# A change to a kernel

A Trainium2 kernel in raw Bass. Each change is traced through the code before it is run; then its result is given, and at the end why.

## The inputs

From the reference program:

~~~python
D_MODEL = 1024
BATCH = 1
SEQ = 256
DEPTH = 2
N_MIXERS = 2
SB_HEADS = 16
SB_HEAD_DIM = D_MODEL // SB_HEADS
SB_BLOCK = 128
RET_HEADS = 4
RET_QK_DIM = D_MODEL // RET_HEADS
RET_V_DIM = 2 * D_MODEL // RET_HEADS
RET_CHUNK = 128
ROPE_BASE = 10000.0
MLP_HIDDEN = 4 * D_MODEL
RMS_EPS = 1e-6
GN_EPS = 1e-6
N_SB_LAYERS = (DEPTH + N_MIXERS - 1) // N_MIXERS
N_RET_LAYERS = DEPTH // N_MIXERS
F32 = jnp.float32
DEPTH_2 = 1
N_META = 16
BLOCK = 128
PAD = BLOCK - N_META
EPS = 1e-6
NEG_INF = -1e30
H_A = 8
DK_A = 128
DV_A = 128
CONV_K = 4
CHUNK = 64
H_B = 8
DH_B = 128
FORGET_BIAS = 2.0
N_KEYS = 128
N_EXPERTS = N_KEYS * N_KEYS
H_P = 8
D_QP = 256
TOPK = 16
PEER_BLOCK = 256
A_QK = H_A * DK_A
A_V = H_A * DV_A
B_W = H_B * DH_B
BRANCH_W = A_V
CONV_CH = 2 * A_QK + A_V
IN_SIZES = (CONV_CH, A_V, H_A, H_A, 3 * B_W, H_B, 2 * D_MODEL)
IN_COLS = 2 * A_QK + 2 * A_V + 2 * H_A + 3 * B_W + H_B + 2 * D_MODEL
_drawn_inputs = setup_inputs
def setup_inputs(seed=0):
    out = dict(first_inputs(seed))
    for name, value in second_inputs(seed + 1).items():
        if name != "x":
            out[name + "_2"] = value
    return out
def setup_inputs(seed=0):
    import zlib
    import numpy as np
    out = dict(_drawn_inputs(seed))
    spreads = {}
    factors = {'norm_mix_2': 4.606,
     'o_norm_a_2': 8.0,
     'q_norm_b_2': 8.0,
     'k_norm_b_2': 8.0,
     'f_bias_2': 4.861,
     'norm_ffn_2': 8.0,
     'peer_wq_2': 4.04,
     'peer_sub_keys_2': 3.98,
     'expert_u_2': 4.446,
     'expert_v_2': 4.003}
    for name, (base, spread) in spreads.items():
        noise = np.random.default_rng([zlib.crc32(name.encode()), seed]).standard_normal(out[name].shape)
        drawn = base * np.exp(spread * noise) if base else spread * noise
        out[name] = jnp.asarray(drawn.astype(out[name].dtype))
    for name, factor in factors.items():
        out[name] = (out[name] * factor).astype(out[name].dtype)
    return out
~~~

## The kernel

This version passes the check below. Parts that the changes do not touch are left out, as marked.

~~~python
from contextlib import ExitStack
import numpy as np
import concourse.bass as bass
from concourse import mybir
F32 = mybir.dt.float32
F32R = mybir.dt.float32r
I32 = mybir.dt.int32
U32 = mybir.dt.uint32
ALU = mybir.AluOpType
ACT = mybir.ActivationFunctionType
AX = mybir.AxisListType.X
P = 128
D = 1024
KD = D // P
S = 256
NT = S // P
META = 16
SM = META + S
# ... lines 19 to 21 left out
H2, DH = 8, 128
HG = 4
# ... lines 24 to 29 left out
SLOTS = 2
# ... lines 31 to 33 left out
UNITS = PEER_H * NT
# ... lines 35 to 38 left out
LN_EXP = "natural_log_exp_and_others"
TILES = [(0, META), (META, P), (META + P, P)]
# ... lines 41 to 56 left out
    at = np.cumsum([0, CONV_CH, D, H2, H2, CONV_CH, H2, 2 * D])
# ... lines 58 to 72 left out
    where, at = {}, 0
# ... lines 74 to 83 left out
    before = (p < f)
# ... lines 85 to 120 left out
class Signal:
    def __init__(self, nc, name):
        self.sem, self.start, self.total = nc.alloc_semaphore(name), {}, 0
    def plan(self, stage, n):
        self.start[stage] = self.total
        self.total += n
    def at(self, stage, k):
        return self.start[stage] + k
class Steps:
    def __init__(self, nc, name):
        self.sem, self.n = nc.alloc_semaphore(name), 0
    def of(self, ins):
        ins.then_inc(self.sem, 1)
        self.n += 1
        return ins
class Dense:
    def __init__(self, name, first, n):
        self.name, self.first, self.n = name, first, n
# ... lines 139 to 152 left out
BETWEEN_FILLS = range(40, 48)
BRANCH_FILLS = range(48, 56)
# ... lines 155 to 158 left out
class Program:
# ... lines 160 to 164 left out
    def place(self, name, shape, dt=F32):
        n = 4 * int(np.prod(shape[1:]))
        t = self.nc.alloc_sbuf_tensor_at(name, shape, dt, offset=self.top)
        self.top += (n + 31) // 32 * 32
        self.most = max(self.most, self.top)
        return t
    def place_constants(self, group):
        t = self.place("sb_" + group, [P, self.ins["constants_" + group].shape[1]])
        for name, (rows, at, n) in self.where[group].items():
            self.C[name] = t[0:rows, at:at + n]
        return t
    def memory(self):
        nc = self.nc
        self.top = self.most = (nc.sbuf_base + 63) // 32 * 32
        self.C = {}
        self.psum = nc.alloc_psum_tensor("banks", [P, 8 * BANK], F32)
# ... lines 181 to 247 left out
        for old, new in (("dkb", "dM"), ("dgam", "dB")):
# ... lines 249 to 254 left out
            kept = self.place(old, [P, HG, SM])
            self.top = max(self.top, end)
            self.d_kb, self.d_gam = (kept, None) if old == "dkb" else (self.d_kb, kept)
        at = self.top
# ... lines 259 to 263 left out
        self.d_last = self.place("dlast", [P, HG, 3])
        self.d_attn = self.place("dattn", [P, 2, HG * P])
        self.d_ktail = self.place("dkt", [P, 3, HG * P])
        self.d_bv = self.place("dbv", [P, 3, HG * P])
# ... lines 268 to 277 stand in the diff
        self.branch = [[self.place(f"branch_{n}0", [P, KD, S], F32R) for n in ("hi", "lo")]]
        self.top = max(self.top, after_sq, after_delta)
        at = self.top
        self.branch.append([self.place(f"branch_{n}1", [P, KD, SM], F32R) for n in ("hi", "lo")])
        self.top = at
        self.fa_qkv = self.place("fa_qkv", [P, 3 * H2, SM])
        self.y[0], self.y[1] = self.place("gates_a", [P, KD, S]), self.y[0]
        self.top = before_mixer
        self.t_peer = self.place_constants("peer")
        self.tokens = self.place("tokens", [P, NT, D])
        self.scores = self.place("key_scores", [P, NT, 2 * PEER_H * KEYS])
# ... lines 289 to 316 left out
    def signals(self):
# ... lines 318 to 331 left out
        self.v_step, self.a_step, self.g_step = (Steps(nc, n + "_step") for n in ("vector", "scalar", "gpsimd"))
        self.st, at = {}, 0
# ... lines 334 to 337 left out
        self.cols_done_v, self.cols_done_a = s("cols_made_by_vector"), s("cols_made_by_scalar")
# ... lines 339 to 354 left out
        for signal, names in ((self.diag_v, ("sb", "ret", "mixer")), (self.diag_a, ("sb", "ret", "mixer"))):
# ... lines 356 to 360 left out
        self.gained, self.gained_squared = nc.alloc_semaphore("rows_gained"), nc.alloc_semaphore("halves_squared")
        self.mixer_sums, self.final_sums = nc.alloc_semaphore("mixer_sums"), nc.alloc_semaphore("final_sums")
        self.h_normed, self.tokens_ready = nc.alloc_semaphore("h_normed"), nc.alloc_semaphore("tokens_ready")
        for name, n_v, n_a in SQUARES:
            self.squared_v.plan(name, n_v)
            self.squared_a.plan(name, n_a)
        for name, n in ROOTS:
            self.rooted.plan(name, n)
        self.turned, self.turned_hi, self.turned_lo = s("pieces_turned"), s("pieces_hi_made"), s("pieces_lo_made")
        for name, n in TURNED:
            for signal in (self.turned, self.turned_hi, self.turned_lo):
                signal.plan(name, n)
        self.sb_put_q, self.sb_put_k = nc.alloc_semaphore("sb_q_put"), nc.alloc_semaphore("sb_k_put")
        (self.sb_log, self.sb_kept, self.sb_capped, self.sb_out_hi) = (
            nc.alloc_semaphore("sb_" + n) for n in ("log_made", "kept", "capped", "out_hi"))
        self.attention = {n: s("attention_" + n) for n in (
            "scores", "moved", "bounded", "exp", "shifted", "differences", "sums", "weights", "values", "outputs")}
        for n, signal in self.attention.items():
            signal.plan("sb", SB_H // 2)
# ... lines 380 to 386 stand in the diff
         self.lam_cum, self.lam_eg, self.lam_tail, self.lam_ready, self.tok_turned, self.tok_ready) = (
            nc.alloc_semaphore(n) for n in (
                "small_hi", "small_lo", "small_rows", "lam_exp_b", "lam_exp_a", "lam_y", "lam_soft", "lam_cum", "lam_eg",
                "lam_tail", "lam_ready", "tok_turned", "tok_ready"))
        self.conv_silu = nc.alloc_semaphore("conv_silu")
        self.conv_moved = nc.alloc_semaphore("conv_padded")
        self.rms_sq, self.rms_sums, self.rms_read, self.rms_ready, self.rms_rows, self.rms_scaled = (
            s(n) for n in ("rms_squares", "rms_sums", "rms_read", "rms_roots", "rms_rows", "rms_scaled"))
        for name, n, parts in (("conv", 2, 2), ("outs", 3, 4)):
            for signal in (self.rms_sq, self.rms_sums, self.rms_read, self.rms_ready):
                signal.plan(name, n)
            self.rms_rows.plan(name, parts * n)
            self.rms_scaled.plan(name, parts * n)
        names = {"rows": 3, "rows_used": 3, "gam": 3, "prod": 3, "prod_used": 3, "turn": 3, "turn_used": 3, "masked": 3, "attn": 2,
                 "back": 3, "A": 3, "eye": 3, "T0": 2, "T0_pool": 1, "B": 15, "M": 15, "M1": 15, "Z": 15, "T": 15, "ks": 2,
                 "rhs": 2, "pv": 3, "vn": 3, "sp": 2, "po": 2, "state": 2, "out": 2}
# ... lines 403 to 407 left out
        self.z_gated = nc.alloc_semaphore("z_gated")
        self.fa_turned, self.fa_gain = nc.alloc_semaphore("fa_v_turned"), nc.alloc_semaphore("fa_gain")
        self.fa_v_put = nc.alloc_semaphore("fa_v_put")
        self.branch_hi = nc.alloc_semaphore("branch_hi_made")
        self.branch_lo = nc.alloc_semaphore("branch_lo_made")
# ... lines 413 to 416 left out
        (self.indexed, self.neg_top, self.gate_exp, self.dots, self.gelu, self.coefs, self.diags, self.added, self.final) = (
            nc.alloc_semaphore(n) for n in ("indices", "neg_top", "gate_exp", "dots", "gelu", "coefs", "diagonals", "rows_added",
                                            "h_final"))
    def attended(self, step, stage, n):
        return self.attention[step].sem, self.attention[step].at(stage, n)
    def bank(self, b, width=BANK):
        return self.psum[:, b * BANK:b * BANK + width]
    def banks(self, first, n, width=BANK):
# ... lines 425 to 431 left out
    def scalar_split(self, b):
        if b >= N_BLOCKS:
            return
        n = BLK // PARTS
        self.act.wait_ge(self.block_full[b % SLOTS], 16 * (b // SLOTS + 1))
        if b >= SLOTS:
            self.act.wait_ge(self.blocks_read, b - SLOTS + 1)
        for p in range(PARTS):
            f = slice(p * n, (p + 1) * n)
            self.act.activation(self.w_hi[b % SLOTS][:, f], self.raw[b % SLOTS][:, f], ACT.Copy).then_inc(self.hi_made, 1)
# ... lines 442 to 460 left out
        pe, st = self.pe, self.st[name]
# ... lines 462 to 483 left out
    def tensor_rows(self, name, n_k, x, turned=None, ready=None):
        pe, st, halves = self.pe, self.st[name], HALVES[name]
        per_half = n_k // ROWS_K
        for u in range(halves):
            for kb in range(per_half):
                b = st.first + u * per_half + kb
                last = u == halves - 1 and kb == per_half - 1
                if last and turned:
                    pe.wait_ge(self.rows_done.sem, self.rows_done.at(name, NT * u))
                    for k in range(KD // 2):
                        for t in range(NT):
                            tr = self.turn_h(turned, k, t)
                        tr.then_inc(self.turned.sem, 1)
                pe.wait_ge(self.lo_made, PARTS * (b + 1))
                if ready and u == 0:
                    pe.wait_ge(*ready(kb))
                w = [y[b % SLOTS][:, :].rearrange("p (k n) -> p k n", k=ROWS_K) for y in (self.w_hi, self.w_lo)]
                for t in range(NT):
                    if kb == 0 and u >= 2:
                        pe.wait_ge(self.rows_done.sem, self.rows_done.at(name, NT * (u - 2) + t + 1))
                    for k in range(ROWS_K):
                        kk = kb * ROWS_K + k
                        mm = self.product(self.rows_bank(name, u, t), [y[:, kk, t * P:(t + 1) * P] for y in x],
                                          [y[:, k, :] for y in w], kk == 0, kk == n_k - 1)
                    if kb == per_half - 1 and t == 0:
                        mm.then_inc(self.tile0.sem, 1)
                mm.then_inc(self.blocks_read, 1)
        if turned:
            for t in range(NT):
                pe.wait_ge(self.rows_done.sem, self.rows_done.at(name, NT * (halves - 1) + t + 1))
                for k in range(KD // 2, KD):
                    if t == 0:
                        pe.wait_ge(self.turned_lo.sem, self.turned_lo.at(turned, k - 3))
                    tr = self.turn_h(turned, k, t)
                    if t == NT - 1:
                        tr.then_inc(self.turned.sem, 1)
    def tensor_turn_first(self, name, turned):
        self.pe.wait_ge(self.rows_done.sem, self.rows_done.at(name, NT))
        for k in range(KD // 2):
            for t in range(NT):
                tr = self.turn_h(turned, k, t)
            tr.then_inc(self.turned.sem, 1)
    def tensor_turn_rest(self, name, turned):
        pe = self.pe
        for t in range(NT):
            pe.wait_ge(self.rows_done.sem, self.rows_done.at(name, NT + t + 1))
            for k in range(KD // 2, KD):
                if t == 0:
                    pe.wait_ge(self.turned_lo.sem, self.turned_lo.at(turned, k - 3))
                tr = self.turn_h(turned, k, t)
# ... lines 534 to 542 left out
        st = self.st[name]
# ... lines 544 to 550 left out
        st, halves = self.st[name], HALVES[name]
# ... lines 552 to 594 left out
        st = self.st[name]
# ... lines 596 to 601 left out
        st = self.st[name]
# ... lines 603 to 631 left out
        self.dve.tensor_scalar(self.diag_root[0][:, :], self.C["ident"][:, :], roots[:, 0:1], None, ALU.mult).then_inc(self.diag_v.sem, 1)
    def scalar_diag(self, name, roots):
        self.act.wait_ge(self.rooted.sem, self.rooted.at(name, 2))
        self.act.activation(self.diag_root[1][:, :], self.C["ident"][:, :], ACT.Copy, scale=roots[:, 1:2]).then_inc(self.diag_a.sem, 1)
# ... lines 636 to 638 left out
    def tensor_turn(self, name, rows, pieces):
        for k in range(pieces):
            if k >= 8:
                self.pe.wait_ge(self.turned_lo.sem, self.turned_lo.at(name, k - 7))
            for ap, n, c in rows:
                tr = self.pe.transpose(self.bank(k % 8)[:, c:c + n], ap[:, k * P:(k + 1) * P], self.C["ident"][0:n, 0:n])
# ... lines 645 to 725 left out
        mm.then_inc(self.attention["scores"].sem, 1)
# ... lines 727 to 736 left out
        mm.then_inc(self.attention["sums"].sem, 1)
# ... lines 738 to 745 left out
        mm.then_inc(self.attention["values"].sem, 1)
# ... lines 747 to 790 left out
        act.activation(self.sb_e[:, c % 2], self.sb_e[:, c % 2], ACT.Exp).then_inc(self.attention["exp"].sem, 1)
# ... lines 792 to 795 left out
        self.act.activation(self.sb_a[:, c % 2], self.sb_a[:, c % 2], ACT.Exp).then_inc(self.attention["weights"].sem, 1)
# ... lines 797 to 843 left out
        dve.scalar_tensor_tensor(self.sb_e[:, c % 2], z, -1.0, z, ALU.mult, ALU.min).then_inc(self.attention["bounded"].sem, 1)
# ... lines 845 to 849 left out
        dve.scalar_tensor_tensor(self.sb_sp[:, b], self.sb_z[:, c % 3], 0.0, self.sb_e[:, b], ALU.max, ALU.add).then_inc(self.attention["shifted"].sem, 1)
# ... lines 851 to 855 left out
        dve.tensor_tensor(self.sb_a[:, b], self.sb_z[:, c % 3], self.banks(2 * b, 2, 384), ALU.subtract).then_inc(self.attention["differences"].sem, 1)
# ... lines 857 to 859 left out
        dve.tensor_tensor(self.sb_o[1][:, c, :], self.bank(2 * (c % 2), S), self.sb_o[0][:, c, :], ALU.subtract).then_inc(self.attention["outputs"].sem, 1)
# ... lines 861 to 881 left out
        st = self.st[up]
# ... lines 883 to 897 left out
        st = self.st[up]
# ... lines 899 to 934 left out
        for kb in range(RET_H):
# ... lines 936 to 943 left out
        for kb in range(2):
# ... lines 945 to 965 left out
        mm.then_inc(self.attention["scores"].sem, 1)
# ... lines 967 to 976 left out
            mm.then_inc(self.attention["values"].sem, 1)
# ... lines 978 to 1049 left out
        dve, st, vg, out = self.dve, self.st["ret_qk"], self.st["ret_vg"].first, self.st["ret_out"].first
# ... lines 1051 to 1140 left out
        dve, st = self.dve, self.st["mlp_down1"]
# ... lines 1142 to 1169 left out
        act, st = self.act, self.st["mlp_down1"]
# ... lines 1171 to 1187 left out
        for name, roots, sums, made in (("mixer", self.mixer_root, self.mixer_sum, self.mixer_sums), ("final", self.rstd, self.final_sum, self.final_sums)):
# ... lines 1189 to 1216 left out
    def row(self, name):
        return self.lam[:, ("beta", "G", "nbe", "tail", "eG", "ncum", "y", "t", "u", "g").index(name), :]
# ... lines 1219 to 1227 left out
    def scalar_small(self):
        act, C, row = self.act, self.C, self.row
# ... lines 1230 to 1235 left out
        for i in range(2):
            if i:
                act.wait_ge(self.lam_cum, 1)
                act.activation(row("eG"), row("G"), ACT.Exp).then_inc(self.lam_eg, 1)
                for c, n in TILES:
                    act.activation(row("tail")[:, c:c + n], row("G")[:, c:c + n], ACT.Exp, scale=-1.0,
                                   bias=row("G")[:, c + n - 1:c + n]).then_inc(self.lam_tail, 1)
# ... lines 1243 to 1246 left out
    def vector_small(self):
        dve, C, row, step = self.dve, self.C, self.row, self.v_step
# ... lines 1249 to 1279 left out
        dve.tensor_tensor_scan(row("ncum"), row("u"), row("t"), 0.0, ALU.mult, ALU.add).then_inc(self.lam_ready, 1)
    def tensor_token_columns(self):
        pe, ps = self.pe, self.bank(3)
        pe.wait_ge(self.lam_ready, 1)
        pe.wait_ge(self.lam_tail, 3)
        for t, (c, n) in enumerate(TILES):
            for j in range(4):
                o = (4 * t + j) * H2
                tr = pe.transpose(ps[0:n, o:o + H2], self.lam[:, j, c:c + n], self.C["ident"][0:H2, 0:H2])
        tr.then_inc(self.tok_turned, 1)
    def vector_token_columns(self):
        dve, ps, w = self.dve, self.bank(3), 4 * H2
# ... lines 1292 to 1300 left out
    def tensor_row_sums(self, name, squares, width):
        pe = self.pe
        for j in range(len(squares)):
            sums = self.bank(7 - j, width)[0:H2, :]
# ... lines 1305 to 1308 left out
    def vector_row_sums(self, name, n, width, total, eps):
        for j in range(n):
            rows, sums = self.lam[:, 9 - j, 0:width], self.bank(7 - j, width)[0:H2, :]
# ... lines 1312 to 1344 left out
        st = self.st["conv"]
# ... lines 1346 to 1353 left out
        pe, st = self.pe, self.st[name]
# ... lines 1355 to 1370 left out
        act, pad, st = self.act, CONV_K - 1, self.st["conv"]
# ... lines 1372 to 1390 left out
        dve, pad, st, step = self.dve, CONV_K - 1, self.st["conv"], self.v_step
# ... lines 1392 to 1414 left out
    def of(self, name, t):
        x = self.d_meta[name][:, :] if t == 0 else self.d_wide[name][:, t - 1, :]
        return x.rearrange("p (h n) -> p h n", h=HG)
    def each(self, constant, n, at=0):
# ... lines 1419 to 1432 left out
    def tensor_fill(self, i):
        pe = self.pe
        name, s, sub, b = self.fill(i)
        x, width = ([y[:, :, META:SM] for y in self.x], S)
        if name == "fa_qkv":
            x, width = self.x, SM
        elif name == "branch_a":
            x = self.branch[0]
        if sub == 0:
            pe.wait_ge(self.lo_made, PARTS * (b + 1))
        if i:
            pe.wait_ge(self.fill_moved, i)
        w = [y[b % SLOTS][:, :].rearrange("p (k n) -> p k n", k=KD) for y in (self.w_hi, self.w_lo)]
        f = slice(sub * P, (sub + 1) * P)
        for k in range(KD):
            mm = self.product(self.bank(FILL_BANK, width), [y[:, k, f] for y in w], [y[:, k, 0:width] for y in x], k == 0, k == KD - 1)
        mm.then_inc(self.blocks_read if sub else self.half_made, 1)
    def scalar_fill(self, i):
        act = self.act
        name, s, sub, b = self.fill(i)
        c = 2 * s + sub
        act.wait_ge(*self.fill_made(i))
        if name == "fa_qkv":
            act.activation(self.fa_qkv[:, c, :], self.bank(FILL_BANK, SM), ACT.Copy).then_inc(self.fill_moved, 1)
        elif name == "delta_z":
            act.activation(self.spent(0)[:, c // HG, c % HG, :], self.bank(FILL_BANK, S), ACT.Silu).then_inc(self.fill_moved, 1)
        else:
            act.activation(self.y[c // KD][:, c % KD, :], self.bank(FILL_BANK, S), ACT.Sigmoid).then_inc(self.fill_moved, 1)
        if sub:
            self.scalar_split(b + SLOTS)
    def vector_fill(self, i):
        name, s, sub, b = self.fill(i)
        if i and sub == 0:
            self.vector_split(b - 1 + SLOTS)
# ... lines 1467 to 1469 left out
    def spent(self, group):
        return self.conv_out[:, :, :].rearrange("p (a g h) n -> p a g h n", a=3, g=2)[:, 0:2, group, :, 0:S]
    def delta_outputs(self):
        return self.conv_out[:, 2 * H2:3 * H2, 0:S]
    def tensor_delta(self, group):
        pe, C, d = self.pe, self.C, self.d
# ... lines 1476 to 1502 left out
                pe.transpose(kt[:, hh * P:(hh + 1) * P], k[:, hh, tile], C["ident"][:, :])
                mm = pe.transpose(vt[:, hh * P:(hh + 1) * P], v[:, hh, tile], C["ident"][:, :])
# ... lines 1505 to 1515 left out
        for lvl in range(1, 7):
            for t in self.active(lvl):
                n, i = TILES[t][1], self.level_count(lvl, t)
                b, tt = self.of("dB", t), self.of("dTT", t)
                ps = self.level_bank(t, 0)
# ... lines 1521 to 1540 left out
        for t, (c, n) in enumerate(TILES):
# ... lines 1542 to 1559 left out
            if t < 2:
                ps = self.bank(2)
# ... lines 1562 to 1564 left out
            if t:
                po, xc = self.bank(3 + t), slice(c - META, c - META + n)
# ... lines 1567 to 1569 left out
                mm.then_inc(d["po"].sem, 1)
# ... lines 1571 to 1613 left out
                act.wait_ge(d["po"].sem, d["po"].at(group, 1))
# ... lines 1615 to 1617 left out
    def vector_delta(self, group):
        dve, d, step = self.dve, self.d, self.v_step
# ... lines 1620 to 1641 left out
        dve.tensor_tensor(self.d_qe[:, :, :], q[:, :, META:SM], rows[:, :, META:SM], ALU.mult).then_inc(d["rows_used"].sem, 1)
        fill(2)
        dve.wait_ge(step.sem, step.n)
        for t, (c, n) in enumerate(TILES):
# ... lines 1646 to 1657 left out
            dve.tensor_tensor(at, at, self.each("earlier", n), ALU.mult).then_inc(d["masked"].sem, 1)
# ... lines 1659 to 1666 left out
            dve.tensor_copy(self.of("dTT", t), self.each("ident", n)).then_inc(d["eye"].sem, 1)
# ... lines 1668 to 1698 left out
        for t, (c, n) in enumerate(TILES):
# ... lines 1700 to 1709 left out
            ps = self.bank(2)
            if t == 0:
                wait("sp", 1)
                dve.tensor_copy(new, ps).then_inc(d["state"].sem, 1)
# ... lines 1714 to 1721 left out
            po, xc = self.bank(3 + t), slice(c - META, c - META + n)
            fill(20 + 2 * t)
            wait("po", t)
            dve.tensor_copy(self.delta_outputs()[:, group * HG:(group + 1) * HG, xc],
                            po[:, :].rearrange("p (h n) -> p h n", h=HG)).then_inc(d["out"].sem, 1)
        fill(25)
    def gpsimd_delta(self, group):
        pool, d, step = self.pool, self.d, self.g_step
# ... lines 1730 to 1750 left out
    def tensor_outs(self):
        pe, C = self.pe, self.C
        v = self.fa_qkv[:, 2 * H2:3 * H2, :]
        fills = iter(BETWEEN_FILLS)
# ... lines 1755 to 1757 left out
        for t, (c, n) in enumerate(TILES):
            for half in range(2):
                ps = self.bank(j)[0:n, :]
                for hh in range(4):
                    tr = pe.transpose(ps[:, hh * P:(hh + 1) * P], v[:, 4 * half + hh, c:c + n], C["ident"][:, :])
                tr.then_inc(self.fa_turned, 1)
                j += 1
        self.tensor_fill(next(fills))
        for i, (squares, width) in enumerate(self.out_squares()):
            pe.wait_ge(self.rms_sq.sem, self.rms_sq.at("outs", i + 1))
            if i:
                pe.wait_ge(self.fa_v_put, i)
            for hd in range(H2):
# ... lines 1771 to 1778 stand in the diff
            i, width = c // 4, S if c < 4 else SM
            pe.wait_ge(self.rms_ready.sem, self.rms_ready.at("outs", i + 1))
            if c >= 3:
                pe.wait_ge(self.rms_scaled.sem, self.rms_scaled.at("outs", c - 2))
            for j in range(2):
                hd = 2 * (c % 4) + j
# ... lines 1785 to 1790 stand in the diff
            ([self.fa_sq[:, j, hd, :] for hd in range(H2)], SM) for j in range(2)]
    def out_sums(self, i):
        return self.bank((6, 0, 1)[i], S if i == 0 else SM)[0:H2, :]
    def scalar_outs(self):
        act, fills = self.act, iter(BETWEEN_FILLS)
        act.wait_ge(self.d["out"].sem, self.d["out"].at(1, 2))
        act.activation(self.spent(1), self.delta_outputs().rearrange("p (a h) n -> p a h n", a=2), ACT.Square).then_inc(self.rms_sq.sem, 1)
# ... lines 1798 to 1805 stand in the diff
            act.wait_ge(self.rms_read.sem, self.rms_read.at("outs", i + 1))
            self.a_step.of(act.activation(rows, rows, ACT.Ln))
            act.wait_ge(self.a_step.sem, self.a_step.n)
            act.activation(rows, rows, ACT.Exp, scale=-0.5).then_inc(self.rms_ready.sem, 1)
        out = self.delta_outputs()
        for c in range(4):
# ... lines 1812 to 1817 stand in the diff
        fills = iter(BETWEEN_FILLS)
        dve.tensor_scalar(ws, C["q_norm"][:, 0:1], DH ** -0.5, None, ALU.mult).then_inc(self.fa_gain, 1)
        self.vector_fill(next(fills))
        q = self.fa_qkv[:, 0:H2, :]
        dve.wait_ge(self.rms_sq.sem, self.rms_sq.at("outs", 1))
        dve.tensor_tensor(self.fa_sq[:, 0], q, q, ALU.mult).then_inc(self.rms_sq.sem, 1)
        j = 0
        for t, (c, n) in enumerate(TILES):
            for half in range(2):
# ... lines 1827 to 1841 stand in the diff
            i, heads = c // 4, slice(2 * (c % 4), 2 * (c % 4) + 2)
            x, width = (out[:, heads, :], S) if i == 0 else (self.fa_qkv[:, (i - 1) * H2 + heads.start:(i - 1) * H2 + heads.stop, :], SM)
            gain = (C["o_norm"], ws, C["k_norm"][:, 0:1])[i]
            dve.wait_ge(self.rms_rows.sem, self.rms_rows.at("outs", c + 1))
            dve.scalar_tensor_tensor(x, x, gain, self.banks(2 * (c % 3), 2, width), ALU.mult, ALU.mult).then_inc(self.rms_scaled.sem, 1)
            if 4 <= c < 8:
                heads = slice(2 * (c - 4), 2 * (c - 4) + 2)
# ... lines 1849 to 1968 stand in the diff
            self.scalar_split(st.first + s + SLOTS)
            act.wait_ge(self.merged, s + 1)
            act.activation(self.branch[0][0][:, 2 * s:2 * s + 2, :], self.y[0][:, 2 * s:2 * s + 2, :], ACT.Copy).then_inc(self.merged_hi, 1)
        self.scalar_rows("mix_out", "peer", self.C["g_peer_cols"])
    def vector_merge(self):
        dve, y, step, st = self.dve, self.y, self.v_step, self.st["branch_b"]
        self.vector_split(st.first - 1 + SLOTS)
        dve.wait_ge(self.fill_moved, len(HALF_BLOCKS))
        for s in range(st.n):
            at = slice(2 * s, 2 * s + 2)
            dve.wait_ge(self.blocks_read, st.first + s + 1)
            dve.tensor_tensor(y[1][:, at, :], self.cols_bank("branch_b", s, S), y[1][:, at, :], ALU.mult).then_inc(self.y_gated, 1)
            dve.wait_ge(self.y_gated, s + 1)
            dve.tensor_tensor(y[0][:, at, :], y[0][:, at, :], y[1][:, at, :], ALU.add).then_inc(self.merged, 1)
            self.vector_split(st.first + s + SLOTS)
            dve.wait_ge(self.merged_hi, s + 1)
            dve.tensor_tensor(self.branch[0][1][:, at, :], y[0][:, at, :], self.branch[0][0][:, at, :],
                              ALU.subtract).then_inc(self.cols_done_v.sem, 1)
        dve.wait_ge(self.h_normed, 2)
        self.vector_rows("mix_out", KD, self.add_to_h, "peer", self.C["g_peer_cols"])
    def tensor_experts(self):
        pe, st, keys = self.pe, self.st["queries"], self.C["keys"]
        def scores(s):
            if s == 0:
                pe.wait_ge(self.peer_landed, 16)
            ps = self.bank(4 + 2 * (s % 2))
# ... lines 1995 to 2003 left out
        for s in range(st.n):
# ... lines 2005 to 2009 left out
            for sub in range(2):
                f = slice(sub * P, (sub + 1) * P)
                for k in range(KD):
                    if s == 0 and sub == 0:
                        pe.wait_ge(self.turned_lo.sem, self.turned_lo.at("peer", k + 1))
# ... lines 2015 to 2035 left out
    def scalar_experts(self):
        act, st = self.act, self.st["queries"]
        self.scalar_squares("peer", self.tokens[:, 1, :])
        def scored(s):
            act.wait_ge(self.keyed, s + 1)
            for t in range(NT):
                act.wait_ge(self.rooted.sem, self.rooted.at("peer", t + 1))
                act.activation(self.scores[:, t, s * 2 * KEYS:(s + 1) * 2 * KEYS], self.bank(4 + 2 * (s % 2))[:, t * 2 * KEYS:(t + 1) * 2 * KEYS],
                               ACT.Copy, scale=self.rstd[:, t:t + 1]).then_inc(self.scored, 1)
        for s in range(st.n):
            act.wait_ge(self.blocks_read, st.first + s + 1)
            act.activation(self.queries[:, s % 2, 1, :], self.query_bank(s, 1), ACT.Copy).then_inc(self.freed_a.sem, 1)
# ... lines 2048 to 2060 left out
    def scalar_gate(self, u):
        self.act.wait_ge(self.neg_top, u + 1)
        self.act.activation(self.gate[:, u, :], self.cand[:, u, :], ACT.Exp, bias=self.soft[:, u, 0:1],
                            accum_out=self.soft[:, u, 1:2]).then_inc(self.gate_exp, 1)
    def scalar_group(self, u, g, k0, k1):
# ... lines 2066 to 2069 left out
        for k in range(k0, k1):
# ... lines 2071 to 2073 left out
            act.activation(self.diag[:, k, :], self.C["ident"][:, :], ACT.Copy, scale=self.coef[:, u, k:k + 1]).then_inc(self.diags, 1)
    def vector_experts(self):
        dve, st = self.dve, self.st["queries"]
        self.vector_squares("peer", self.tokens[:, 0, :])
        for s in range(st.n):
# ... lines 2079 to 2083 left out
            if s == 1:
                dve.wait_ge(self.peer_landed, 16)
                for t in range(NT):
                    dve.wait_ge(self.rooted.sem, self.rooted.at("peer", t + 1))
# ... lines 2088 to 2104 left out
        dve, step, i, t = self.dve, self.v_step, u // NT, u % NT
# ... lines 2106 to 2136 left out
        dve, t, step = self.dve, u % NT, self.v_step
# ... lines 2138 to 2214 left out
        act.wait_ge(self.rows_done.sem, self.rows_done.at("mix_out", 4))
# ... lines 2216 to 2239 left out
        dve.wait_ge(self.rows_done.sem, self.rows_done.at("mix_out", 4))
# ... lines 2241 to 2261 left out
def host_arrays(a):
    weights, small = weight_stream(a)
# ... lines 2264 to 2283 left out
~~~

## The check

Each version is built for the chip and then run in the instruction-level simulator with its race detector on. The run must end, and the outputs must be finite and agree with the reference within bounds. A version can fail by a data race, a semaphore race, a deadlock, NaN or inf, wrong values, a read of memory that it has not written, or a refusal by the build. The simulator fills memory that was never written with NaN and refuses most reads of bytes that still belong to an earlier tile. The race detector takes semaphore waits and drains, with what follows from them, as order. Queue order serves between TensorE's matmuls and transposes, except in the row-tile case below; on another engine it does not order a compute instruction's write after an earlier compute instruction's read, whatever the distance. It also counts as data races, when nothing orders them, two engines on one PSUM bank and 32-partition quadrant, reads included; two matmuls from different row tiles of one tiling mode into one bank and quadrant; and two Pool instructions in which different Q7 cores both read or both write the same 16 partitions, the cores being counted from each operand's start partition. A wait on an engine's compute instruction covers its earlier compute instructions. Most reads of SBUF or PSUM bytes last written under another tensor's name are refused, padding included.

## Change 1, to the kernel above

~~~diff
--- before.py
+++ after.py
@@ -268,10 +268,10 @@
         after_delta = self.top
         self.top = delta
         self.y = [self.place("gates0", [P, KD, S]), None]
-        self.fa_x = [self.place(f"fa_x{b}", [P, SM]) for b in range(4)]
-        self.fa_p = [self.place(f"fa_p{b}", [P, 3, P]) for b in range(2)]
+        self.fa_x = self.place("fa_x", [P, 2, NT, SM])
+        self.fa_p = self.place("fa_p", [P, 5, P])
         self.fa_v = self.place("fa_v", [P, 3, H2 * P])
-        self.fa_stat = self.place("fa_stat", [P, 16, 4])
+        self.fa_stat = self.place("fa_stat", [P, H2, 3, NT])
         at = self.top
         self.fa_sq = self.place("fa_sq", [P, 2, H2, SM])
         after_sq, self.top = self.top, at
@@ -380,7 +380,7 @@
             if n in ("scores", "values"):
                 signal.plan("ret", RET_H * (NT if n == "values" else 1))
             if n != "moved":
-                signal.plan("fa", H2 * NT)
+                signal.plan("fa", H2)
         (self.ret_rot_q, self.ret_rot_k, self.ret_v_put, self.ret_g_put, self.ret_decayed, self.ret_var, self.ret_root, self.ret_gated) = (nc.alloc_semaphore("ret_" + n) for n in (
             "q_rotated", "k_rotated", "v_put", "gates_put", "decayed", "variance", "root", "gated"))
         (self.small_hi_made, self.small_lo_made, self.small_done, self.lam_exp_b, self.lam_exp_a, self.lam_y, self.lam_soft,
@@ -1771,8 +1771,7 @@
                 mm = pe.matmul(self.out_sums(i), C["to_row"][:, hd * H2:(hd + 1) * H2], squares[hd], start=(hd == 0), stop=(hd == H2 - 1))
             mm.then_inc(self.rms_sums.sem, 1)
             self.tensor_fill(next(fills))
-        for i in fills:
-            self.tensor_fill(i)
+        self.tensor_fill(next(fills))
         pe.wait_ge(self.fa_v_put, 6)
         pe.wait_ge(self.rms_read.sem, self.rms_read.at("outs", 3))
         for c in range(12):
@@ -1785,6 +1784,8 @@
                 mm = pe.matmul(self.bank(2 * (c % 3) + j, width), C["pick"][:, hd * P:(hd + 1) * P], self.row(self.OUTS[i])[:, 0:width],
                                start=True, stop=True)
             mm.then_inc(self.rms_rows.sem, 1)
+            if c in (3, 7, 11):
+                self.tensor_fill(next(fills))
     def out_squares(self):
         o = self.spent(1)
         return [([o[:, hd // HG, hd % HG, :] for hd in range(H2)], S)] + [
@@ -1798,8 +1799,8 @@
         self.scalar_fill(next(fills))
         act.wait_ge(self.rms_sq.sem, self.rms_sq.at("outs", 2))
         act.activation(self.fa_sq[:, 1], self.fa_qkv[:, H2:2 * H2, :], ACT.Square).then_inc(self.rms_sq.sem, 1)
-        for i in fills:
-            self.scalar_fill(i)
+        for _ in range(4):
+            self.scalar_fill(next(fills))
         act.preload_act_table_set(LN_EXP)
         for i, name in enumerate(self.OUTS):
             rows = self.row(name)[:, 0:S if i == 0 else SM]
@@ -1812,6 +1813,9 @@
             heads = slice(2 * c, 2 * c + 2)
             act.wait_ge(self.rms_scaled.sem, self.rms_scaled.at("outs", c + 1))
             act.activation(self.branch[0][0][:, heads, :], out[:, heads, :], ACT.Copy).then_inc(self.branch_hi, 1)
+        for i in fills:
+            self.scalar_fill(i)
+        act.preload_act_table_set(LN_EXP)
     def vector_outs(self):
         dve, C, step, ws = self.dve, self.C, self.v_step, self.stat[:, 0:1]
         out, z = self.delta_outputs(), self.spent(0)
@@ -1827,15 +1831,15 @@
                 dve.wait_ge(self.fa_turned, j + 1)
                 dve.tensor_copy(self.fa_v[0:n, t, half * 512:half * 512 + 512], self.bank(j)[0:n, :]).then_inc(self.fa_v_put, 1)
                 j += 1
-        for i in fills:
-            self.vector_fill(i)
-            if i == BETWEEN_FILLS[2]:
-                dve.tensor_tensor(out.rearrange("p (a h) n -> p a h n", a=2), out.rearrange("p (a h) n -> p a h n", a=2), z,
-                                  ALU.mult).then_inc(self.z_gated, 1)
         for i, name in enumerate(self.OUTS):
+            self.vector_fill(next(fills))
             width = S if i == 0 else SM
             dve.wait_ge(self.rms_sums.sem, self.rms_sums.at("outs", i + 1))
             dve.tensor_scalar(self.row(name)[:, 0:width], self.out_sums(i), 1.0 / DH, EPS, ALU.mult, ALU.add).then_inc(self.rms_read.sem, 1)
+            if i == 0:
+                dve.tensor_tensor(out.rearrange("p (a h) n -> p a h n", a=2), out.rearrange("p (a h) n -> p a h n", a=2), z,
+                                  ALU.mult).then_inc(self.z_gated, 1)
+        self.vector_fill(next(fills))
         dve.wait_ge(self.z_gated, 1)
         dve.wait_ge(self.fa_gain, 1)
         for c in range(12):
@@ -1849,120 +1853,126 @@
                 dve.wait_ge(self.branch_hi, c - 3)
                 dve.tensor_tensor(self.branch[0][1][:, heads, :], out[:, heads, :], self.branch[0][0][:, heads, :],
                                   ALU.subtract).then_inc(self.branch_lo, 1)
-    UNITS = [(h, t) for h in range(H2) for t in range(NT)]
+            if c in (3, 7, 11):
+                self.vector_fill(next(fills))
     def tensor_forgetting(self):
         pe, C = self.pe, self.C
         q, k = self.fa_qkv[:, 0:H2, :], self.fa_qkv[:, H2:2 * H2, :]
-        pe.wait_ge(self.rms_scaled.sem, self.rms_scaled.at("outs", 12))
-        fills = iter(BRANCH_FILLS)
-        for i in range(len(self.UNITS) + 3):
-            u = i
-            if u < len(self.UNITS):
-                h, t = self.UNITS[u]
-                w = META + P * (t + 1)
-                ps = self.bank(u % 3, w)
-                if u >= 3:
-                    pe.wait_ge(*self.attended("shifted", "fa", u - 2))
-                pe.matmul(ps, q[:, h, META + t * P:META + (t + 1) * P], k[:, h, 0:w], start=True, stop=False)
-                pe.matmul(ps, C["pick"][0:H2, h * P:(h + 1) * P], self.row("ncum")[:, 0:w], start=False, stop=True).then_inc(self.attention["scores"].sem, 1)
-                if u % 2:
-                    if u == 1:
-                        pe.wait_ge(self.branch_lo, 4)
-                    self.tensor_fill(next(fills))
-            u = i - 2
-            if 0 <= u < len(self.UNITS):
-                h, t = self.UNITS[u]
-                ps, x = self.bank(3 + u % 2), self.fa_x[u % 4]
-                pe.wait_ge(*self.attended("differences", "fa", u + 1))
-                if u >= 2:
-                    pe.wait_ge(*self.attended("weights", "fa", u - 1))
-                for j in range(t + 2):
-                    c, n = TILES[j]
-                    tr = pe.transpose(ps[0:n, j * P:(j + 1) * P], x[:, c:c + n], C["ident"][:, :])
+        for i in range(H2 + 2):
+            if i < H2:
+                pe.wait_ge(self.rms_scaled.sem, self.rms_scaled.at("outs", 9 + i // 2))
+                if i >= 2:
+                    pe.wait_ge(*self.attended("shifted", "fa", i - 1))
+                for t in range(NT):
+                    w = META + P * (t + 1)
+                    ps = self.fa_scores(i, t)
+                    pe.matmul(ps, q[:, i, META + t * P:META + (t + 1) * P], k[:, i, 0:w], start=True, stop=False)
+                    mm = pe.matmul(ps, C["pick"][0:H2, i * P:(i + 1) * P], self.row("ncum")[:, 0:w], start=False, stop=True)
+                mm.then_inc(self.attention["scores"].sem, 1)
+            h = i - 2
+            if h >= 0:
+                pe.wait_ge(*self.attended("weights", "fa", h + 1))
+                if h:
+                    pe.wait_ge(*self.attended("outputs", "fa", h))
+                for t in range(NT):
+                    for j in range(t + 2):
+                        n = TILES[j][1]
+                        mm = pe.matmul(self.fa_values(t, 1), self.fa_v[0:n, j, h * P:(h + 1) * P], self.fa_p[0:n, 2 * t + j, :],
+                                       start=(j == 0), stop=(j == t + 1))
+                mm.then_inc(self.attention["values"].sem, 1)
+            if i < H2:
+                if i == 0:
+                    pe.wait_ge(self.branch_lo, 4)
+                self.tensor_fill(BRANCH_FILLS[i])
+            h = i - 1
+            if 0 <= h < H2:
+                pe.wait_ge(*self.attended("differences", "fa", h + 1))
+                if h:
+                    pe.wait_ge(*self.attended("weights", "fa", h))
+                for t in range(NT):
+                    for j in range(t + 2):
+                        c, n = TILES[j]
+                        tr = pe.transpose(self.bank(4 + t)[0:n, j * P:(j + 1) * P], self.fa_x[:, h % 2, t, c:c + n], C["ident"][:, :])
                 tr.then_inc(self.attention["sums"].sem, 1)
-            u = i - 3
-            if 0 <= u < len(self.UNITS):
-                h, t = self.UNITS[u]
-                po, p = self.bank(5 + u % 2, P), self.fa_p[u % 2]
-                pe.wait_ge(*self.attended("weights", "fa", u + 1))
-                if u >= 2:
-                    pe.wait_ge(*self.attended("outputs", "fa", u - 1))
-                for j in range(t + 2):
-                    n = TILES[j][1]
-                    mm = pe.matmul(po, self.fa_v[0:n, j, h * P:(h + 1) * P], p[0:n, j, :], start=(j == 0), stop=(j == t + 1))
-                mm.then_inc(self.attention["values"].sem, 1)
+    def fa_scores(self, h, t):
+        return self.bank(2 * (h % 2) + t, META + P * (t + 1))
+    def fa_values(self, t, tiles):
+        return self.bank(6)[:, t * P:(t + tiles) * P]
     def scalar_forgetting(self):
-        act = self.act
-        for i in range(len(self.UNITS) + 5):
-            u = i - 2
-            if 0 <= u < len(self.UNITS):
-                h, t = self.UNITS[u]
-                ps, p = self.bank(3 + u % 2), self.fa_p[u % 2]
-                act.wait_ge(*self.attended("sums", "fa", u + 1))
-                if u >= 2:
-                    act.wait_ge(*self.attended("values", "fa", u - 1))
-                act.activation(p[0:META, 0, :], ps[0:META, 0:P], ACT.Copy)
-                act.activation(p[:, 1:t + 2, :], ps[:, P:(t + 2) * P].rearrange("p (a b) -> p a b", b=P), ACT.Copy).then_inc(self.attention["weights"].sem, 1)
-            u = i
-            if u < len(self.UNITS):
-                w = META + P * (self.UNITS[u][1] + 1)
-                x = self.fa_x[u % 4][:, 0:w]
-                act.wait_ge(*self.attended("bounded", "fa", u + 1))
-                act.activation(x, x, ACT.Exp, bias=self.fa_stat[:, u, 0:1], accum_out=self.fa_stat[:, u, 1:2]).then_inc(self.attention["exp"].sem, 1)
-            u = i - 4
-            if 0 <= u < len(self.UNITS) and u % 2:
-                h = self.UNITS[u][0]
-                act.wait_ge(*self.attended("outputs", "fa", u + 1))
+        act, fs = self.act, self.fa_stat
+        for i in range(H2 + 3):
+            if i < H2:
+                act.wait_ge(*self.attended("bounded", "fa", i + 1))
+                for t in range(NT):
+                    x = self.fa_x[:, i % 2, t, 0:META + P * (t + 1)]
+                    e = act.activation(x, x, ACT.Exp, bias=fs[:, i, 0, t:t + 1], accum_out=fs[:, i, 1, t:t + 1])
+                e.then_inc(self.attention["exp"].sem, 1)
+            h = i - 3
+            if h >= 0:
+                act.wait_ge(*self.attended("outputs", "fa", h + 1))
                 act.activation(self.branch[1][0][:, h, 0:S], self.spent(1)[:, h // HG, h % HG, :], ACT.Copy).then_inc(self.branch_hi, 1)
-            if i >= 4 and i % 4 == 0 and i < len(self.UNITS) + 4:
-                self.scalar_split(self.st["branch_a"].first + i // 4 - 1 + SLOTS)
+            h = i - 1
+            if 0 <= h < H2:
+                act.wait_ge(*self.attended("sums", "fa", h + 1))
+                if h:
+                    act.wait_ge(*self.attended("values", "fa", h))
+                for t in range(NT):
+                    ps = self.bank(4 + t)
+                    act.activation(self.fa_p[0:META, 2 * t, :], ps[0:META, 0:P], ACT.Copy)
+                    p = act.activation(self.fa_p[:, 2 * t + 1:3 * t + 2, :], ps[:, P:(t + 2) * P].rearrange("p (a b) -> p a b", b=P), ACT.Copy)
+                p.then_inc(self.attention["weights"].sem, 1)
+            if i < H2 and i % 2:
+                self.scalar_split(self.st["branch_a"].first + i // 2 + SLOTS)
     def vector_forgetting(self):
-        dve, C, step = self.dve, self.C, self.v_step
-        fs, fills = self.fa_stat, iter(BRANCH_FILLS)
-        for i in range(len(self.UNITS) + 5):
-            u = i - 2
-            if 0 <= u < len(self.UNITS):
-                h, t = self.UNITS[u]
-                w = META + P * (t + 1)
-                x = self.fa_x[u % 4][:, 0:w]
-                dve.wait_ge(*self.attended("exp", "fa", u + 1))
-                step.of(dve.reciprocal(fs[:, u, 2:3], fs[:, u, 1:2]))
-                dve.wait_ge(step.sem, step.n)
-                dve.tensor_scalar(x, x, fs[:, u, 2:3], None, ALU.mult).then_inc(self.attention["differences"].sem, 1)
-            u = i - 3
-            if 0 <= u < len(self.UNITS):
-                h, t = self.UNITS[u]
-                dve.wait_ge(*self.attended("values", "fa", u + 1))
-                dve.tensor_copy(self.spent(1)[:, h // HG, h % HG, t * P:(t + 1) * P], self.bank(5 + u % 2, P)).then_inc(self.attention["outputs"].sem, 1)
-            u = i
-            if u < len(self.UNITS):
-                w = META + P * (self.UNITS[u][1] + 1)
-                x = self.fa_x[u % 4][:, 0:w]
-                dve.wait_ge(*self.attended("scores", "fa", u + 1))
-                if u >= 4:
-                    dve.wait_ge(*self.attended("sums", "fa", u - 3))
-                dve.tensor_tensor(x, self.bank(u % 3, w), C["causal"][:, SM - w:SM], ALU.add).then_inc(self.attention["shifted"].sem, 1)
-                dve.wait_ge(*self.attended("shifted", "fa", u + 1))
-                dve.tensor_reduce(fs[:, u, 0:1], x, AX, ALU.max, negate=True).then_inc(self.attention["bounded"].sem, 1)
-            if 2 <= i <= len(self.UNITS) and i % 2 == 0:
-                f = next(fills)
+        dve, C, step, fs = self.dve, self.C, self.v_step, self.fa_stat
+        for i in range(H2 + 3):
+            if 1 <= i <= H2:
+                f = BRANCH_FILLS[i - 1]
                 name, s, sub, b = self.fill(f)
                 y = self.y[0][:, 2 * s + sub, :]
                 dve.wait_ge(*self.fill_made(f))
                 dve.tensor_tensor(y, self.bank(FILL_BANK, S), y, ALU.mult).then_inc(self.fill_moved, 1)
-                self.vector_fill(f)
-            u = i - 4
-            if 0 <= u < len(self.UNITS) and u % 2:
-                h = self.UNITS[u][0]
-                dve.wait_ge(self.branch_hi, 4 + u // 2 + 1)
+            if i < H2:
+                dve.wait_ge(*self.attended("scores", "fa", i + 1))
+                if i >= 2:
+                    dve.wait_ge(*self.attended("sums", "fa", i - 1))
+                for t in range(NT):
+                    w = META + P * (t + 1)
+                    x = dve.tensor_tensor(self.fa_x[:, i % 2, t, 0:w], self.fa_scores(i, t), C["causal"][:, SM - w:SM], ALU.add)
+                    if t == 0:
+                        step.of(x)
+                x.then_inc(self.attention["shifted"].sem, 1)
+                dve.wait_ge(step.sem, step.n)
+                for t in range(NT):
+                    if t:
+                        dve.wait_ge(*self.attended("shifted", "fa", i + 1))
+                    m = dve.tensor_reduce(fs[:, i, 0, t:t + 1], self.fa_x[:, i % 2, t, 0:META + P * (t + 1)], AX, ALU.max, negate=True)
+                m.then_inc(self.attention["bounded"].sem, 1)
+            h = i - 2
+            if 0 <= h < H2:
+                dve.wait_ge(*self.attended("values", "fa", h + 1))
+                dve.tensor_copy(self.spent(1)[:, h // HG, h % HG, :], self.fa_values(0, NT)).then_inc(self.attention["outputs"].sem, 1)
+            if i < H2:
+                if i % 2:
+                    self.vector_fill(BRANCH_FILLS[i - 1])
+                dve.wait_ge(*self.attended("exp", "fa", i + 1))
+                step.of(dve.reciprocal(fs[:, i, 2, :], fs[:, i, 1, :]))
+                dve.wait_ge(step.sem, step.n)
+                for t in range(NT):
+                    x = self.fa_x[:, i % 2, t, 0:META + P * (t + 1)]
+                    r = dve.tensor_scalar(x, x, fs[:, i, 2, t:t + 1], None, ALU.mult)
+                r.then_inc(self.attention["differences"].sem, 1)
+            h = i - 3
+            if h >= 0:
+                dve.wait_ge(self.branch_hi, 4 + h + 1)
                 dve.tensor_tensor(self.branch[1][1][:, h, 0:S], self.spent(1)[:, h // HG, h % HG, :], self.branch[1][0][:, h, 0:S],
                                   ALU.subtract).then_inc(self.branch_lo, 1)
     def tensor_merge(self):
         pe = self.pe
         pe.wait_ge(self.branch_lo, 4 + H2)
         self.tensor_cols("branch_b", self.branch[1], S)
-        pe.wait_ge(self.cols_done_v.sem, self.cols_done_v.at("branch_b", 4))
-        self.tensor_rows("mix_out", KD, self.branch[0], "peer")
+        self.tensor_rows("mix_out", KD, self.branch[0], "peer",
+                         lambda kb: (self.cols_done_v.sem, self.cols_done_v.at("branch_b", 2 * kb + 2)))
     def scalar_merge(self):
         act, st = self.act, self.st["branch_b"]
         for s in range(st.n):
~~~

### Trace

1. The diff, hunk by hunk.
   - `memory`: `fa_x` becomes [P,2,NT,SM], `fa_p` [P,5,P], `fa_stat` [P,H2,3,NT].
   - `signals`: the "fa" attention counts are per head, 8 instead of 16.
   - `tensor_outs`: one fill after the sums, then fills at c = 3, 7, 11.
   - `scalar_outs`: four fills before the roots, the rest after the `branch_hi` copies, then a second table preload.
   - `vector_outs`: fills go between the row-sum reads, the z gating moves after read 0, and fills come at c = 3, 7, 11.
   - Forgetting on PE, ACT and DVE: one head per trip. Scores use banks 2*(h%2)+t, transposes 4+t, values bank 6. The wait for all 12 `rms_scaled` becomes `9 + i // 2`.
   - `tensor_merge`: the wait for all four `cols_done_v` becomes a per-block `ready`.

2. Space and indices. `fa_x` was 4 x 1088 = 4352 bytes and is 4352 now; `fa_p` goes from 3072 to 2560, `fa_stat` from 256 to 192. Nothing grows. In `fa_p`, ACT writes slot 2t on 16 rows and `2*t+1:3*t+2`, so slots 0, 1 for t=0 and 2, 3:5 for t=1. PE reads `fa_p[0:n, 2*t+j]`, so 0, 1 and 2, 3, 4, with n=16 for j=0. Every byte read has a writer under that name.

3. Fill counts. There are eight `BETWEEN_FILLS`, 40 to 47. The printed PE calls are 1 + 3 + 1 + 3 = 8. DVE has 1 + 3 + 1 + 3 = 8. ACT has 1 + 4 and then the remaining 3. The counts match.

4. Can the moved fills deadlock? PE fill 44 needs the lo half of the block two earlier in the split chain, which DVE makes in fill 42. DVE fill 44 needs ACT's split after ACT fill 43, which needs only PE fill 43. PE fill 46 (after c=7) waits `fill_moved` 46, which is ACT fill 45, queued after `rms_scaled` 4. DVE reaches 4 at c=3 without needing fill 45. DVE fill 46 needs ACT's split after fill 45, and PE fill 45 is already issued. PE fill 47 needs only ACT fill 46. The chain advances.

5. Does the z gating come too early? It overwrites `out`, which ACT squares; DVE has waited `rms_sq` 1. That square is queued on ACT after fills 0 to 39, so the same wait covers the Silu writes of z if `delta_z` lies among them. The fill order is left out, but the old code gated after fill 42 with no printed wait on PE or ACT that later fills alone would give. Nothing printed breaks here.

6. Table sets. Fills 45 to 47 use Sigmoid after `preload_act_table_set(LN_EXP)`. The Trainium skill's ScalarE page says a compiler pass places a load before each activation that needs one, so this costs time rather than values.

7. Does the new `rms_scaled` wait cover the operands? q of head i is scaled at c = 4 + i//2 and k at c = 8 + i//2. The count after c is c+1, so 9 + i//2 covers both. For i=0 that is c=4 and c=8, count 9. The SBUF operands are covered.

8. Does it cover the banks? `tensor_outs` writes `self.bank(2 * (c % 3) + j, width)`, and DVE reads `self.banks(2 * (c % 3), 2, width)` and then increments `rms_scaled`. The last trips:
   - c=8: banks 4, 5; read done at count 9.
   - c=9: banks 0, 1; read done at count 10.
   - c=10: banks 2, 3; read done at count 11.
   - c=11: banks 4, 5; read done at count 12. PE waits `at("outs", c - 2)` = 9 before writing it.

   Forgetting i=0 then writes `fa_scores(0, t)`, banks 0 and 1, all 128 partitions, with start=True, after waiting only for count 9. DVE's c=9 read of banks 0 and 1 may still be pending or running.

9. Does another PE wait between them imply count 10? After c=11 PE runs fill 47, sub 1, so it has no `lo_made` wait. It waits `fill_moved` 47, meaning ACT fill 46. ACT reached that after `rms_scaled` 4, `branch_hi` and `fill_made(46)`; PE fill 46 precedes PE's c=8. None follows DVE's c=9. The `shifted` wait starts only at i=2. So no edge runs from DVE's c=9 read to PE's i=0 write.

10. The same on trip i=1: the wait is 9 + 0 = 9, and the banks are 2 and 3, which DVE reads at c=10 (count 11). The fill in between waits `branch_lo` 4 (DVE c=7), `fill_moved` 48 (ACT fill 47) and `lo_made` from DVE's fill 46, issued after c=7. All stop short of c=10. On trip i=2 the `shifted` wait for head 0 comes from DVE after c=11, so later trips are ordered. Transposes into banks 4 and 5 wait `differences` 1, also after c=11. The hole is exactly trips 0 and 1. The removed line `self.rms_scaled.at("outs", 12)` was what covered them.

11. The rest of forgetting. PE i=1 needs `fill_moved` 49, which DVE makes at the top of i=1. `sums` 1 follows `differences` 1 from DVE i=0. ACT then makes `weights` 1, PE i=2 makes `values` 1, and DVE i=2 copies out. Splits on DVE at i=1, 3, 5, 7 match ACT's blocks first+2 to first+5, and each is one trip behind. No cycle appears.

12. Merge. `ready(0)` waits two slices, `ready(1)` four, which covers the hi and lo halves if a rows block holds four k slices. Whether `rows_bank("mix_out", 0, t)` shares banks with `cols_bank("branch_b", 2..3)` is left out, so no finding rests on it.

13. Weighing. The score matmuls of heads 0 and 1 write PSUM banks 0 to 3 while DVE's reads for c=9 and c=10 are unordered against them. The Trainium skill's PSUM page says a PE write against a VectorE read in one bank and quadrant must be semaphore-guarded; the hardware does not arbitrate. The missing edge is missing on every schedule, and it also risks wrong k scaling. The forecast is a data race.

Verdict before the run: it fails with a data race (chance of passing: 4 in 100).

### Result

The version failed with a data race.

~~~text
PsumBankConflict: PSUM bank conflict (core 0): PE WRITE(banks) and the earlier DVE READ(banks) both use PSUM bank 0, partitions 0-31, and nothing orders them: the earlier instruction is DVE instruction #874 and engine PE is only synchronized with DVE instructions through #873.
Prior Instruction I-13871 : DVE TensorScalarPtr wait:S[rms_rows]>=14 out=[dt.float32@fa_qkv_140_set+2720:[[6528, 128], [1, 544]]] in=[dt.float32@fa_qkv_140_set+2720:[[6528, 128], [1, 544]], dt.float32@sb_always_70_set+2738:[[2934, 128], [1, 1]], dt.float32@banks_set:[[4096, 128], [512, 2], [1, 272]]] op0=AluOpType.mult reverse0=False op1=AluOpType.mult reverse1=False apply_transpose=False is_tensor_scalar_addr=False is_scalar_tensor_tensor=True is_tensor_tensor_scan=False negate_second_output=False  update:S[rms_scaled]++1
Current Instruction I-7683 :  PE Matmult wait:S[rms_scaled]>=13 out=[dt.float32@banks_set:[[4096, 128], [1, 144]]] in=[dt.float32@fa_qkv_140_set+2176:[[6528, 128], [1, 144]], dt.float32@fa_qkv_140_set+16:[[6528, 128], [1, 128]]] start_tensor_calc=True stop_tensor_calc=False tile_size=(128, 128) tile_position=(0, 0) 
~~~

## Trying a fix

Steps 8 to 10 found it: the message's wait for 13 is the four "conv" counts plus 9, and `rms_rows` 14 marks DVE's c=9 read of bank 0. Trip 0 needs count 10, trip 1 count 11; waiting there keeps the early start.

~~~diff
--- before.py
+++ after.py
@@ -1861,5 +1861,5 @@
         for i in range(H2 + 2):
             if i < H2:
-                pe.wait_ge(self.rms_scaled.sem, self.rms_scaled.at("outs", 9 + i // 2))
+                pe.wait_ge(self.rms_scaled.sem, self.rms_scaled.at("outs", min(10 + i, 12)))
                 if i >= 2:
                     pe.wait_ge(*self.attended("shifted", "fa", i - 1))
~~~

Count 10 puts DVE's read of banks 0 and 1 before trip 0, and 11 that of banks 2 and 3 before trip 1. From trip 2 the count is 12, which `shifted` already implies. Every count is at least the old 9 + i // 2, so q and k stay covered. DVE reaches 12 without anything from forgetting, so no deadlock appears. The remaining risk is a hidden fault in the merge, whose bank maps are left out. Chance of passing: 80 in 100.

The patched version passed the check.

The pass confirms that counts 10 and 11 order the first two trips after DVE's reads, with no second fault shown; the patched version was not run on a chip. The patch cures the fault. From trip 2 the count of 12 adds no order, since `shifted` already follows c=11. The patch gives up the overlap of trip 0 with the read of c=9 and of trip 1 with that of c=10, which is the fault itself.

## Why change 1 failed

The deciding rule is that two engines on one PSUM bank and quadrant need an order. It comes from the check and from the Trainium skill's PSUM page. The change's count covered the q and k operands but not the banks. In the original kernel `self.rms_scaled.at("outs", 12)` protected them.

A chip would be harmed whenever the two overlap: `PSUM_COLLISION`, wrong reads and therefore wrong k scaling.

The trace in hindsight. Step 8 decided it, by setting count 9 against the bank read at c=9; steps 9 and 10 ruled out another edge.

Step 11 is false in "match ACT's blocks first+2 to first+5, and each is one trip behind". `self.vector_fill(BRANCH_FILLS[i - 1])` splits `b - 1 + SLOTS`, so with fill 48 on the first `branch_a` block DVE splits first+1 to first+4. Its i=3 takes the block that ACT split at i=1, two trips back. The "No cycle" finding stands.

Step 4 misnames a block in "the block two earlier in the split chain". `tensor_fill` waits `PARTS * (b + 1)`, the lo half of fill 44's own block, and DVE's fill 42, one block earlier, makes it as `b - 1 + SLOTS`. Its finding that the chain advances stands.

Steps 5 and 12 rested partly on left-out lines (fill order, bank maps). The patched version keeps the moved gating, fills and per-block merge wait and passes, which settles those doubts and step 4's deadlock question for the simulator.

To carry over. When a wait for a whole phase is narrowed to the operands a trip needs, also recount it against the last access by another engine to every PSUM bank and quadrant that the trip touches, unless another wait already orders the two. That access may sit at a later count than the operands.
